# A change to a kernel

A Trainium2 kernel in raw Bass. Each change is traced through the code before it is run; then its result is given, and at the end why.

## The inputs

From the reference program:

~~~python
D_MODEL = 1024
BATCH = 1
SEQ = 128
DEPTH = 2
DEC_BATCH = 1
DEC_SEQ = 256
PAST_LEN = 128
GRID_W = 64
D_CONV = D_MODEL // 4
D_HYENA = D_MODEL // 4
D_ATTN = D_MODEL - D_CONV - D_HYENA
DIFF_DK = 64
N_HEADS = D_ATTN // (2 * DIFF_DK)
DIFF_DV = 2 * DIFF_DK
IN_COLS = 2 * D_CONV + 3 * D_HYENA + 3 * D_ATTN
CONV_WIDTH = 31
SHORT_WIDTH = 3
HYENA_ORDER = 2
HYENA_EMB = 17
HYENA_BANDS = (HYENA_EMB - 1) // 2
HYENA_HIDDEN = 64
HYENA_MIN_DECAY = math.log(1e-2) / 1.5
HYENA_MAX_DECAY = math.log(1e-2) / 0.3
N_EXPERTS = 64
TOP_K = 8
N_GROUPS = 8
TOPK_GROUPS = 4
GROUP_SCORE_TOP = 2
D_EXPERT = 256
D_SHARED = 256
ROUTED_SCALE = 2.5
EXPERT_BLOCK = 128
Q_BLOCK = 128
ROPE_BASE = 10000.0
EPS = 1e-6
N_MOD = 6
kernel_name = 'diff_hymba_flow_step'
~~~

The reference program's inputs, by name, type and shape:

~~~text
x_prompt: float32 [1, 128, 1024]
x_sample: float32 [1, 256, 1024]
cache_k: float32 [1, 2, 4, 128, 128]
cache_v: float32 [1, 2, 4, 128, 128]
c: float32 [1, 1024]
c_ctx: float32 [1024]
w_mod: float32 [2, 1024, 6144]
b_mod: float32 [2, 6144]
g_pre_mix: float32 [2, 1024]
g_post_mix: float32 [2, 1024]
g_pre_ffn: float32 [2, 1024]
g_post_ffn: float32 [2, 1024]
w_in: float32 [2, 1024, 2816]
w_out: float32 [2, 1024, 1024]
conv_w: float32 [2, 31, 256]
conv_b: float32 [2, 256]
conv_ln_g: float32 [2, 256]
conv_ln_b: float32 [2, 256]
hy_short_w: float32 [2, 3, 768]
hy_short_b: float32 [2, 768]
hy_w1: float32 [2, 17, 64]
hy_b1: float32 [2, 64]
hy_w2: float32 [2, 64, 64]
hy_b2: float32 [2, 64]
hy_freq: float32 [2, 64]
hy_w3: float32 [2, 64, 1024]
hy_bias: float32 [2, 2, 256]
lam_q1: float32 [2, 64]
lam_k1: float32 [2, 64]
lam_q2: float32 [2, 64]
lam_k2: float32 [2, 64]
subln_g: float32 [2, 128]
router_w: float32 [2, 1024, 64]
router_b: float32 [2, 64]
exp_w_gate: float32 [2, 64, 1024, 256]
exp_w_up: float32 [2, 64, 1024, 256]
exp_w_down: float32 [2, 64, 256, 1024]
sh_w_gate: float32 [2, 1024, 256]
sh_w_up: float32 [2, 1024, 256]
sh_w_down: float32 [2, 256, 1024]
~~~

## The kernel

This version passes the check below. Parts that the changes do not touch are left out, as marked.

~~~python
import math
from contextlib import ExitStack
import concourse.bass as bass
from concourse import mybir
F32 = mybir.dt.float32
F32R = mybir.dt.float32r
ALU = mybir.AluOpType
ACT = mybir.ActivationFunctionType
AX = mybir.AxisListType.X
P = 128
DM = 1024
KD = DM // P
DEPTH = 2
NT = 3
TOK = NT * P
# ... lines 16 to 22 left out
CAW = CBW - CW + 1
NE = 64
DE = 256
EPS = 1e-6
NMOD = 12
NCH = NMOD + 3 + 3 + 2
SLOTS = 3
CHW = 4096
EXW = 3 * KD * DE
NPC = 6
# ... lines 33 to 57 left out
    def sig(self, ins, sem):
        ins.then_inc(sem, 1)
        self.n[id(sem)] = self.n.get(id(sem), 0) + 1
    def wait(self, sem, back=0):
# ... lines 62 to 66 left out
def build(nc, I, O):
    lam_init = [0.8 - 0.6 * math.exp(-0.3 * l) for l in range(DEPTH)]
    with ExitStack() as ctx:
        def sb(name, shape, dt=F32, c=ctx):
            return c.enter_context(nc.sbuf_tensor(name, shape, dt))
        X = sb("X", [P, NT, DM])
        with ExitStack() as ht:
# ... lines 74 to 81 stand in the diff
        PR = sb("PR", [P, NPAR])
        COND = sb("COND", [P, KD, 2])
        MODC = sb("MODC", [P, 6, KD, 2])
        ASC = sb("ASC", [P, 2, KD, 2])
        GC = sb("GC", [P, 2, KD, 2])
        ST = sb("ST", [P, 64])
        HALF = sb("HALF", [P, 4])
# ... lines 89 to 94 stand in the diff
            RW = sb("RW", [P, 6, RWW], c=mx)
            CO = sb("CO", [P, 6, TOK], c=mx)
            CB = sb("CB", [P, 2, CBW], c=mx)
            CA = sb("CA", [P, 2, CAW], c=mx)
            SG = sb("SG", [P, 2, TOK], c=mx)
            KS = sb("KS", [P, NT, 2, 2, 256], c=mx)
            QT = sb("QT", [P, NH, TOK], c=mx)
            KT = sb("KT", [P, NH, 512], c=mx)
            VC = sb("VC", [P, NH, P], c=mx)
# ... lines 104 to 111 stand in the diff
            WDL = sb("WDL", [P, 2, 2, 512], F32R, c=me)
            EH = sb("EH", [P, 2, KD, P], F32R, c=me)
            EL = sb("EL", [P, 2, KD, P], F32R, c=me)
            AH = sb("AH", [P, 2, P], F32R, c=me)
            AL = sb("AL", [P, 2, P], F32R, c=me)
            SEL_ = sb("SELT", [P, NT, P], F32R, c=me)
            RHE = sb("RHE", [P, NT, 4], F32R, c=me)
            RH = sb("RH", [P, NT, NE, 2], F32R, c=me)
# ... lines 120 to 126 left out
        GSC = RSM[:, 0:24].rearrange("p (t g) -> p t g", t=NT)
        CM1 = RSM[:, 24:88].rearrange("p (i j) -> p i j", i=8)
        CM2 = RSM[:, 88:152].rearrange("p (i j) -> p i j", i=8)
# ... lines 130 to 135 stand in the diff
        PS = [ctx.enter_context(nc.psum_tensor(f"PS{i}", [P, 512], F32)) for i in range(8)]
        def cst(name, rows=P):
            a, b = CONST[name]
            return CST[0:rows, a:b]
        def par(name, rows=P):
            a, b = PAR[name]
            return PR[0:rows, a:b]
        ident = cst("ident")
        CN = CB[:, :, :].rearrange("p a b -> p (a b)")[:, 0:2 * TOK].rearrange("p (c n) -> p c n", c=2)
# ... lines 145 to 151 left out
        FEATS, W1 = PR[64:81, w3a:w3a + TOK], PR[64:81, w3a + TOK:w3a + TOK + 64]
# ... lines 153 to 166 left out
        def piece(q, b):
            if q < 4:
                ks = slice(2 * q, 2 * q + 2)
                return (rawgu[b][:, ks], WGH[:, ks, :].rearrange("p k (w f) -> p k w f", w=2),
                        WGL[:, ks, :].rearrange("p k (w f) -> p k w f", w=2))
            return rawdn[b][:, q - 4], WDH[:, q - 4], WDL[:, q - 4]
        sems = {}
        def sem(name):
            if name not in sems:
                sems[name] = ctx.enter_context(nc.semaphore(name))
            return sems[name]
        const_in, par_in, ctx_in, kv_out, y_out = map(
            sem, ("const_in", "par_in", "ctx_in", "kv_out", "y_out"))
        chunk_in = [sem(f"chunk_in{i}") for i in range(SLOTS)]
        class Mix:
            def __init__(self, l):
# ... lines 183 to 188 stand in the diff
                self.sh_gu = sem(f"sh_gu_{l}")
                self.sh_at = sem(f"sh_at_{l}")
                self.sh_dn = sem(f"sh_dn_{l}")
                self.sh_sig = sem(f"sh_sig_{l}")
                self.sh_a1 = sem(f"sh_a1_{l}")
# ... lines 194 to 217 stand in the diff
             "pe_hid", "pe_filt", "pe_spec", "mod_used", "pe_grow", "pe_hT", "pe_u", "pe_ztr", "pe_zspec",
             "pe_conv", "pe_ln", "pe_qk", "pe_S", "pe_PT", "pe_O", "pe_OT", "pe_y", "pe_rt", "pe_tk",
             "pe_pos"))
        (a_hid, a_spec, a_cond, a_lam, a_grow, a_ss, a_hT, a_u, a_zt, a_ln, a_qk, a_exp, a_PT, a_oss, a_OT,
         a_yss, a_rt, a_tk) = map(sem, (
             "a_hid", "a_spec", "a_cond", "a_lam", "a_grow", "a_ss", "a_hT", "a_u", "a_zt", "a_ln", "a_qk",
             "a_exp", "a_PT", "a_oss", "a_OT", "a_yss", "a_rt", "a_tk"))
        (d_cond, d_fr, d_arg, d_filt, d_mod, d_ms, d_xn, d_hT, d_u, d_cv, d_sc, d_rope, d_ln, d_zs, d_gate,
         d_max, d_P, d_oms, d_on, d_yms, d_x, d_rt, d_tk, d_pos, d_res, d_lam) = map(sem, (
             "d_cond", "d_fr", "d_arg", "d_filt", "d_mod", "d_ms", "d_xn", "d_hT", "d_u", "d_cv", "d_sc",
             "d_rope", "d_ln", "d_zs", "d_gate", "d_max", "d_P", "d_oms", "d_on", "d_yms", "d_x", "d_rt", "d_tk",
             "d_pos", "d_res", "d_lam"))
        p_half, p_pad, p_pow = map(sem, ("p_half", "p_pad", "p_pow"))
        K_FILT, K_MOD, K_AU, K_DU, K_CV, K_SC, K_ROPE, K_LN, K_ZS, K_GATE, K_P, K_RT, K_POS = (
# ... lines 232 to 244 left out
        def _(sp):
            def chunk(l, i):
# ... lines 247 to 249 left out
                elif j < NMOD:
                    sp.wait_ge(mod_used, NMOD * l + j + 1)
                elif j < NMOD + 3:
                    sp.wait_ge(pe_u, 19 * l + min(4 * (j - NMOD + 1), 10))
                else:
                    sp.wait_ge(pe_u, 19 * l + 10 + 3 * (j - NMOD - 2))
                if i < NMOD:
                    src = I["wmod"][l, i]
                elif i < NMOD + 3:
                    src = I["wfm"][l, :, (i - NMOD) * CHW:min((i - NMOD + 1) * CHW, 10 * DM)]
                elif i < NMOD + 6:
                    src = I["wtm"][l, i - NMOD - 3]
                else:
                    src = I["wo"][l, i - NMOD - 6]
                s = i % SLOTS
                sp.dma_start(RING[:, s * CHW:s * CHW + src.shape[-1]], src).then_inc(chunk_in[s], 16)
            def expert(m, b, gate, up, down):
                sp.dma_start(raw[b][:, 0:2048], gate).then_inc(m.raw_in[b], 16)
                sp.dma_start(raw[b][:, 2048:4096], up).then_inc(m.raw_in[b], 16)
# ... lines 269 to 276 stand in the diff
            sp.dma_start(X[:, :, :], I["x"]).then_inc(const_in, 16)
            for l in range(DEPTH):
                for i in range(SLOTS):
                    chunk(l, i)
                if l > 0:
                    sp.wait_ge(d_x, 6 * l)
                sp.dma_start(KT[:, :, P:2 * P], I["ck"][l]).then_inc(ctx_in, 16)
                sp.dma_start(VC[:, :, :], I["cv"][l]).then_inc(ctx_in, 16)
                for i in range(SLOTS, NCH):
                    chunk(l, i)
                for c, out in ((1, "ok"), (2, "ov")):
                    sp.wait_ge(a_u, K_AU * l + au(10 + 3 * c))
                    sp.dma_start(O[out][0, l].rearrange("h s d -> s h d"),
                                 QKV[:, 0, 512 * c:512 * c + 512].rearrange("p (h d) -> p h d", h=NH)).then_inc(kv_out, 16)
                sp.wait_ge(pe_y, 6 * (l + 1))
                m = mixes[l]
                expert(m, 0, I["sh_w_gate"][l].rearrange("(p k) n -> p (k n)", p=P),
                       I["sh_w_up"][l].rearrange("(p k) n -> p (k n)", p=P),
# ... lines 295 to 320 stand in the diff
            own.do(nc.gpsimd.memset(HALF[:, :], -0.5), p_half)
# ... lines 322 to 327 stand in the diff
                own.sig(nc.gpsimd.memset(CB[:, :, :], 0.0), p_pad)
                own.sig(nc.gpsimd.memset(RW[:, :, :], 0.0), p_pad)
                power(d_ms, 2 * l + 1, 3, 3)
                for u in range(NUN):
# ... lines 332 to 337 stand in the diff
            def mod_chunk(l, i):
                s = i % SLOTS
# ... lines 340 to 344 left out
                for k in range(KD):
                    for c in range(4):
                        col = (sec * KD + k) * 2
                        mm = nc.tensor.matmul(PS[0][:, col:col + 2], w[:, c, k, :], COND[:, 4 * hf + c, :],
                                              start=(i == 0 and k == 0 and c == 0), stop=(i == NMOD - 1),
                                              skip_group_check=True)
                mm.then_inc(mod_used, 1)
            def spectra(l, q):
# ... lines 353 to 356 left out
                for part, f in ((0, FA), (1, FB)):
                    if q == 0:
                        w = cst("cf1" if part == 0 else "sf1")
# ... lines 360 to 375 left out
            def to_features(l, r):
                pe.wait_ge(d_xn, 6 * l + 3 * r + 3)
                for k in range(KD):
# ... lines 379 to 383 left out
                    for t in range(NT):
                        dst = PS[4 + k % 2][:, 0:P] if t == 0 else PS[k % 4][:, t * P:(t + 1) * P]
                        mm = nc.tensor.transpose(dst, XNK[:, t, k, :], ident)
# ... lines 387 to 395 left out
            def gate_up(m, q, b):
                for k in (2 * q, 2 * q + 1):
                    nc.tensor.matmul(PS[6][:, :], EH[:, b, k, :], WGH[:, k, :], start=(k == 0), stop=False)
                    nc.tensor.matmul(PS[6][:, :], EH[:, b, k, :], WGL[:, k, :], start=False, stop=False)
                    mm = nc.tensor.matmul(PS[6][:, :], EL[:, b, k, :], WGH[:, k, :], start=False, stop=(k == KD - 1))
                return mm
            def down(hf, dst):
                for j in range(2):
                    nc.tensor.matmul(dst, AH[:, j, :], WDH[:, hf, j, :], start=(j == 0), stop=False)
# ... lines 405 to 410 stand in the diff
                    pe.wait_ge(m.sh_el, t + 1)
                    if t == 0:
                        pe.wait_ge(a_rt, l + 1)
                    for q in range(4):
                        pe.wait_ge(m.w_split, q + 1)
                        mm = gate_up(m, q, t % 2)
                    mm.then_inc(m.sh_gu, 1)
                    if t == 0:
                        pe.wait_ge(d_rt, K_RT * (l + 1))
                        for a in range(NT + 1):
                            n = min(a + 1, NT)
                            for c in range(n):
                                w = cst("before") if c == a else cst("mean")
                                mm = nc.tensor.matmul(PS[7][:, a * NE:(a + 1) * NE], w, SELM[:, c, :],
                                                      start=(c == 0), stop=(c == n - 1))
                        mm.then_inc(pe_pos, 1)
                        pe.wait_ge(d_pos, K_POS * (l + 1))
                    pe.wait_ge(m.sh_act, t + 1)
                    for j in range(2):
                        mm = nc.tensor.transpose(PS[7][:, j * P:(j + 1) * P], ACTV.rearrange("p (q j) -> p j q", j=2)[:, j, :], ident)
# ... lines 431 to 525 stand in the diff
                if l > 0:
                    pe.wait_ge(d_x, 6 * l)
                nc.tensor.matmul(PS[7][0:64, 0:TOK], W1, FEATS, start=True, stop=True).then_inc(pe_hid, 1)
                mod_chunk(l, 0)
                pe.wait_ge(a_hid, 2 * l + 1)
                nc.tensor.matmul(PS[7][0:64, 0:TOK], par("w2", 64), HID[:, 3, :], start=True, stop=True).then_inc(pe_hid, 1)
                mod_chunk(l, 1)
                pe.wait_ge(a_hid, 2 * l + 2)
                for t in range(NT):
# ... lines 535 to 537 left out
                    for half in range(2):
                        mm = nc.tensor.matmul(PS[b + half][:, :], HID[:, 4, t * P:(t + 1) * P],
                                              par("w3", 64)[:, half * 512:(half + 1) * 512], start=True, stop=True)
# ... lines 541 to 594 left out
                for o in range(2):
# ... lines 596 to 605 left out
                    for q in range(NT):
                        for part in range(2):
                            dst = PS[q][:, part * 256:(part + 1) * 256]
# ... lines 609 to 632 left out
                for i in range(NUN + 2):
# ... lines 634 to 664 left out
                    if i >= 2:
# ... lines 666 to 669 left out
                        nc.tensor.transpose(PS[6][:, 0:P], ON[:, u % 2, :], ident).then_inc(pe_OT, 1)
# ... lines 671 to 693 left out
                for t in range(NT):
                    for hf in range(2):
# ... lines 696 to 698 left out
                        mm.then_inc(pe_tk, 1)
                mixture_pe(l)
        @block.scalar
        def _(act):
            own = Own(act)
            sc = nc.scalar
# ... lines 705 to 717 left out
            def features(l, r):
                for k in range(KD):
                    act.wait_ge(pe_hT, 8 * (2 * l + r) + k + 1)
                    own.sig(sc.activation(HT[:, k, 0:P], PS[4 + k % 2][:, 0:P], ACT.Identity,
                                          bias=MODC[:, 3 * r, k, 0:1], scale=ASC[:, r, k, 0:1]), a_hT)
            def y_squares(l, r, ready):
                for t in range(NT):
                    for hf in range(2):
                        ready(t, hf)
                        own.sig(sc.activation(SCR[:, 0:512], PS[2 * t + hf][:, :], ACT.Square,
                                              accum_out=ST[:, 6 + 2 * t + hf:7 + 2 * t + hf]), a_yss)
                        own.wait(a_yss)
            def mixture_act(l):
                m = mixes[l]
                def raws(b, n):
                    act.wait_ge(m.raw_in[b], n)
                def rnd(q, b):
                    src, high, _ = piece(q, b)
                    sc.activation(high, src, ACT.Copy).then_inc(m.w_round, 1)
                def tokens(t):
                    if t == 2:
                        act.wait_ge(m.sh_gu, 1)
                    sc.activation(EH[:, t % 2, :, :], HT[:, :, t * P:(t + 1) * P], ACT.Copy).then_inc(m.sh_eh, 1)
                own.wait(a_hT)
                tokens(0)
                raws(0, 48)
# ... lines 744 to 752 stand in the diff
                for t in range(NT):
                    act.wait_ge(m.sh_gu, t + 1)
                    if t == 0:
                        act.wait_ge(d_pos, K_POS * (l + 1))
                    else:
                        act.wait_ge(m.sh_a1, t)
                    sc.activation(SGM, PS[6][:, 0:DE], ACT.Sigmoid).then_inc(m.sh_sig, 1)
                    if t == 0:
                        tokens(2)
                    act.wait_ge(m.sh_at, t + 1)
                    if t > 0:
# ... lines 764 to 787 stand in the diff
                        if hf == 0 and prev:
                            act.wait_ge(m.sc_done, E)
                        sc.activation(YH[:, hf * 512:(hf + 1) * 512], PS[6 + hf][:, :], ACT.Copy).then_inc(m.a_y, 1)
                        if nxt:
                            rnd(4 + hf, b)
                def a_round(E0, half):
# ... lines 794 to 801 stand in the diff
                        step(2 * i + E0, 0, 48 * i + (48 * half + 96))
                        step(2 * i + (E0 + 1), 1, 48 * i + (48 * half + 96))
                    step(E0 + (NE - 2), 0, 48 * half + (48 * (NE // 2 - 1) + 96))
                    step(E0 + (NE - 1), 1, None, nxt=False)
                    act.wait_ge(m.sc_done, E0 + NE)
                act.wait_ge(m.sh_dn, NT)
                a_round(0, 0)
                with act.If(rounds > 1):
                    with act.Fori(1, rounds) as r:
                        a_round(NE * r, NE // 2 * r)
            act.wait_ge(const_in, 32)
            own.sig(sc.activation(COND[:, :, :].rearrange("p k c -> p (k c)"), cst("cond"), ACT.Sigmoid), a_cond)
            for l in range(DEPTH):
                act.wait_ge(par_in, 16 * (l + 1))
                squares(l, 0)
                for n in range(2):
                    act.wait_ge(d_arg, 8 * l + 4 * (n + 1))
                    own.sig(sc.activation(HID[:, 3 + n, :], HID[:, 2, :], ACT.Sin, scale=2 * math.pi), a_hid)
                act.wait_ge(d_fr, 5 * (l + 1))
                own.sig(sc.activation(ST[:, 34:36], ST[:, 32:34], ACT.Exp), a_lam)
# ... lines 822 to 890 left out
                def y_ready(t, hf):
# ... lines 892 to 904 left out
        def _(dve):
# ... lines 906 to 919 left out
            def residual(l, r):
# ... lines 921 to 926 left out
                for t in range(NT):
                    c = 0 if t == 0 else 1
                    for hf in range(2):
                        cols = slice(hf * 512, (hf + 1) * 512)
# ... lines 931 to 962 left out
            def slots(l):
                for c in range(NT):
                    w = WTOK[:, c, :]
                    do(v.tensor_copy(RH[:, c, :, 0], w), d_pos)
                    do(v.tensor_tensor(RH[:, c, :, 1], w, RH[:, c, :, 0].bitcast(F32), ALU.subtract), d_pos)
                    do(v.tensor_copy(RHE[:, c, 2:3], cst("tokid")[:, c:c + 1]), d_pos)
                    do(v.tensor_scalar(RHE[:, c, 3:4], cst("tokid")[:, c:c + 1], 0.0, None, ALU.mult), d_pos)
                dve.wait_ge(pe_pos, l + 1)
                before = PS[7][:, 0:NT * NE].rearrange("p (t e) -> p t e", t=NT)
                do(v.scalar_tensor_tensor(out=POS, in0=before, scalar=256.0, in1=SELM, op0=ALU.mult, op1=ALU.mult), d_pos)
                do(v.tensor_tensor(POS, POS, SELM, ALU.add), d_pos)
                do(v.tensor_scalar(POS, POS, -1.0, None, ALU.add), d_pos)
                do(v.tensor_reduce(RSM[:, 190:191], PS[7][:, NT * NE:(NT + 1) * NE], AX, ALU.max), d_pos)
                do(v.tensor_scalar(RSM[:, 191:192], RSM[:, 190:191], P / 256.0, 1.0, ALU.is_gt, ALU.add), d_pos)
                do(v.tensor_scalar(RSM[:, 192:193], RSM[:, 190:191], 2 * P / 256.0, RSM[:, 191:192], ALU.is_gt, ALU.add), d_pos)
                do(v.tensor_copy(NRD[:, :], RSM[:, 192:193]), d_pos)
            def mixture_dve(l):
                m = mixes[l]
                def split(n, q, b):
                    dve.wait_ge(m.w_round, n)
                    src, high, low = piece(q, b)
                    v.tensor_tensor(low, src, high.bitcast(F32), ALU.subtract).then_inc(m.w_split, 1)
                def tokens(t):
                    dve.wait_ge(m.sh_eh, t + 1)
                    v.tensor_tensor(EL[:, t % 2, :, :], HT[:, :, t * P:(t + 1) * P], EH[:, t % 2, :, :].bitcast(F32),
                                    ALU.subtract).then_inc(m.sh_el, 1)
                dve.wait_ge(kv_out, 32 * (l + 1))
# ... lines 990 to 1001 stand in the diff
                slots(l)
                for t in range(NT):
# ... lines 1004 to 1008 left out
                        tokens(2)
                    dve.wait_ge(m.sh_ah, t + 1)
# ... lines 1011 to 1076 stand in the diff
                               cst("cond"), ALU.mult), d_cond)
            for l in range(DEPTH):
                dve.wait_ge(par_in, 16 * (l + 1))
# ... lines 1080 to 1084 left out
                do(v.tensor_reduce(ST[:, 32:34], FW[:, 0:P].rearrange("p (a b) -> p a b", a=2), AX, ALU.add), d_fr)
                for n in range(2):
# ... lines 1087 to 1089 left out
                    do(v.tensor_scalar(HID[:, 0, :], PS[7][0:64, 0:TOK], FRS[:, 0:1], FRS[:, 1 + n:2 + n], ALU.mult, ALU.add), d_arg)
                    do(v.tensor_scalar(HID[:, 1, :], HID[:, 0, :], MAGIC, -MAGIC, ALU.add, ALU.add), d_arg)
                    do(v.tensor_tensor(HID[:, 2, :], HID[:, 0, :], HID[:, 1, :], ALU.subtract), d_arg)
                    do(v.tensor_scalar(HID[:, 2, :], HID[:, 2, :], 0.4999999, -0.4999999, ALU.min, ALU.max), d_arg)
                dve.wait_ge(a_lam, l + 1)
                do(v.tensor_scalar(ST[:, 36:37], ST[:, 34:35], ST[:, 35:36], lam_init[l], ALU.subtract, ALU.add), d_lam)
                win = cst("win").rearrange("p (t n) -> p t n", t=NT)
                win0 = cst("win0").rearrange("p (t n) -> p t n", t=NT)
# ... lines 1098 to 1125 left out
                for w in range(CW):
                    for c in range(2):
                        src = CB[:, c, w:w + CAW]
# ... lines 1129 to 1140 left out
                for w in range(3):
                    for c in range(6):
                        for first, n, off in ((0, P, 0), (P, 256, P + 1)):
                            src = RW[:, c, off + w:off + w + n]
                            dst = CO[:, c, first:first + n]
# ... lines 1146 to 1148 left out
                                sig(v.tensor_scalar(dst, src, sw[:, c, 0:1], par("sb")[:, c:c + 1], ALU.mult, ALU.add), d_sc)
# ... lines 1150 to 1189 left out
                def z_gate(o):
                    for c in range(2):
# ... lines 1192 to 1195 left out
                        dst = z if o == 0 else YT[:, 2 + c, :]
# ... lines 1197 to 1249 left out
def _constants():
    import numpy as np
    c = {"ident": np.eye(P), "mean": np.full((P, P), 1.0 / 256), "tri": np.tile((np.arange(8)[None] < np.arange(8)[:, None]).reshape(1, 64), (P, 1))}
# ... lines 1253 to 1273 left out
    c["iota"] = np.tile(np.arange(TOK), (P, 1))
# ... lines 1275 to 1277 left out
    pos = np.arange(256)
# ... lines 1279 to 1344 left out
~~~

## The check

Each version is built for the chip and then run in the instruction-level simulator with its race detector on. The run must end, and the outputs must be finite and agree with the reference within bounds. A version can fail by a data race, a semaphore race, a deadlock, NaN or inf, wrong values, a read of memory that it has not written, or a refusal by the build. The simulator fills memory that was never written with NaN and refuses most reads of bytes that still belong to an earlier tile. The race detector takes semaphore waits and drains, with what follows from them, as order. Queue order serves between TensorE's matmuls and transposes, except in the row-tile case below; on another engine it does not order a compute instruction's write after an earlier compute instruction's read, whatever the distance. It also counts as data races, when nothing orders them, two engines on one PSUM bank and 32-partition quadrant, reads included; two matmuls from different row tiles of one tiling mode into one bank and quadrant; and two Pool instructions in which different Q7 cores both read or both write the same 16 partitions, the cores being counted from each operand's start partition. A wait on an engine's compute instruction covers its earlier compute instructions. Most reads of SBUF or PSUM bytes last written under another tensor's name are refused, padding included.

## Change 1, to the kernel above

~~~diff
--- before.py
+++ after.py
@@ -74,8 +74,8 @@
             HT = sb("HT", [P, KD, TOK], c=ht)
         YH = sb("YH", [P, DM], F32R)
         YL = sb("YL", [P, DM], F32R)
-        SCAT = sb("SCAT", [P, TOK], F32R)
-        sb("FILL", [P, KD * TOK - 2 * DM - TOK])
+        SCAT = sb("SCAT", [P, 2, TOK], F32R)
+        sb("unused", [P, KD * TOK - 2 * DM - 2 * TOK])
         RING = sb("RING", [P, SLOTS * CHW])
         GROW = sb("GROW", [P, 2, DM])
         CST = sb("CST", [P, NCONST])
@@ -89,6 +89,9 @@
         SCR = sb("SCR", [P, 1088])
         RSM = sb("RSM", [P, 200])
         NRD = sb("NRD", [P, 1], mybir.dt.int32)
+        IDX = sb("IDX", [P, 2], mybir.dt.int32)
+        h_rows = nc.dram_tensor("h_rows", [TOK, DM], F32, kind="Internal").ap()
+        PASSED = sb("PASSED", [1, 32])
         with ExitStack() as mx:
             QKV = sb("QKV", [P, NT, 3 * 512], c=mx)
             YT = sb("YT", [P, 8, TOK], c=mx)
@@ -104,8 +107,8 @@
             YS = sb("YS", [P, NT, 2, 256], c=mx)
             ON = sb("ON", [P, 2, P], c=mx)
         with ExitStack() as me:
-            TH = sb("TH", [P, NT, KD, P], F32R, c=me)
-            TL = sb("TL", [P, NT, KD, P], F32R, c=me)
+            HTOK = sb("HTOK", [P, NT, DM], c=me)
+            XG = sb("XG", [P, 2, DM], c=me)
             WGH = sb("WGH", [P, KD, 512], F32R, c=me)
             WGL = sb("WGL", [P, KD, 512], F32R, c=me)
             WDH = sb("WDH", [P, 2, 2, 512], F32R, c=me)
@@ -130,6 +133,7 @@
         RNK, PEN, TOP = RSM[:, 152:160], RSM[:, 160:168], RSM[:, 168:176]
         SUM = RSM[:, 176:178]
         LST = RSM[:, 180:188].rearrange("p (b c) -> p b c", b=2)
+        PCOL = RSM[:, 194:197]
         POS = RS3
         ACTV = SCR[:, 192:448]
         SGM = SCR[:, 448:704]
@@ -183,6 +187,7 @@
                 self.raw_in = [sem(f"raw_in{b}_{l}") for b in range(2)]
                 self.w_round = sem(f"w_round_{l}")
                 self.w_split = sem(f"w_split_{l}")
+                self.w_split4 = sem(f"w_split4_{l}")
                 self.pe_piece = sem(f"pe_piece_{l}")
                 self.sh_eh = sem(f"sh_eh_{l}")
                 self.sh_el = sem(f"sh_el_{l}")
@@ -194,24 +199,28 @@
                 self.sh_act = sem(f"sh_act_{l}")
                 self.sh_ah = sem(f"sh_ah_{l}")
                 self.sh_al = sem(f"sh_al_{l}")
-                self.d_sel = sem(f"d_sel_{l}")
-                self.pe_fill = sem(f"pe_fill_{l}")
-                self.ev_fill = sem(f"ev_fill_{l}")
+                self.h_out = sem(f"h_out_{l}")
+                self.p_shift = sem(f"p_shift_{l}")
+                self.p_rhe = sem(f"p_rhe_{l}")
+                self.p_sel = sem(f"p_sel_{l}")
+                self.p_scat = sem(f"p_scat_{l}")
+                self.rows_in = [sem(f"rows_in{b}_{l}") for b in range(2)]
                 self.pe_list = sem(f"pe_list_{l}")
-                self.pe_at = sem(f"pe_at_{l}")
+                self.d_lcp = sem(f"d_lcp_{l}")
+                self.d_lw = sem(f"d_lw_{l}")
+                self.d_list = sem(f"d_list_{l}")
+                self.pe_rows = sem(f"pe_rows_{l}")
+                self.a_eh = sem(f"a_eh_{l}")
+                self.d_el = sem(f"d_el_{l}")
                 self.a_sig = sem(f"a_sig_{l}")
                 self.d_a1 = sem(f"d_a1_{l}")
                 self.d_act = sem(f"d_act_{l}")
+                self.pe_at = sem(f"pe_at_{l}")
                 self.a_h = sem(f"a_h_{l}")
                 self.d_al = sem(f"d_al_{l}")
-                self.d_list = sem(f"d_list_{l}")
-                self.d_scat = sem(f"d_scat_{l}")
                 self.a_y = sem(f"a_y_{l}")
                 self.y_ready = sem(f"y_ready_{l}")
                 self.sc_done = sem(f"sc_done_{l}")
-                self.d_shift = sem(f"d_shift_{l}")
-                self.d_rhe = sem(f"d_rhe_{l}")
-                self.d_lcp = sem(f"d_lcp_{l}")
         mixes = [Mix(l) for l in range(DEPTH)]
         (pe_hid, pe_filt, pe_spec, mod_used, pe_grow, pe_hT, pe_u, pe_ztr, pe_zspec, pe_conv, pe_ln, pe_qk,
          pe_S, pe_PT, pe_O, pe_OT, pe_y, pe_rt, pe_tk, pe_pos) = map(sem, (
@@ -269,8 +278,9 @@
                 sp.dma_start(raw[b][:, 4096:6144], down).then_inc(m.raw_in[b], 16)
             def row(w, l, e):
                 return w[l, bass.ds(e, 1)].rearrange("a (p k) n -> p (a k n)", p=P)
-            def routed(m, l, e, b, seen):
-                sp.wait_ge(m.w_split, seen)
+            def routed(m, l, e, b, before):
+                sp.wait_ge(m.w_split, (NPC - 1) * before)
+                sp.wait_ge(m.w_split4, before)
                 expert(m, b, row(I["exp_w_gate"], l, e), row(I["exp_w_up"], l, e), row(I["exp_w_down"], l, e))
             sp.dma_start(CST[:, :], I["consts"]).then_inc(const_in, 16)
             sp.dma_start(PR[:, :], I["par"][0]).then_inc(par_in, 16)
@@ -295,26 +305,33 @@
                        I["sh_w_down"][l].rearrange("(p k) n -> p (k n)", p=P))
                 sp.wait_ge(m.w_split, 1)
                 expert(m, 1, row(I["exp_w_gate"], l, 0), row(I["exp_w_up"], l, 0), row(I["exp_w_down"], l, 0))
+                for t in range(NT):
+                    sp.wait_ge(a_tk, 3 * l + t + 1)
+                    sp.wait_ge(d_tk, 3 * l + t + 1)
+                    sp.dma_start(h_rows[t * P:(t + 1) * P], HTOK[:, t, :]).then_inc(m.h_out, 16)
+                routed(m, l, 1, 0, 1)
                 sp.wait_ge(d_pos, K_POS * (l + 1))
                 if l + 1 < DEPTH:
                     sp.dma_start(PR[:, :], I["par"][l + 1]).then_inc(par_in, 16)
-                routed(m, l, 1, 0, NPC)
                 rounds = sp.value_load(NRD[0:1, 0:1], min_val=1, max_val=NT)
                 with sp.Fori(0, NE // 2 - 1) as i:
-                    routed(m, l, 2 * i + 2, 1, 12 * i + 2 * NPC)
-                    routed(m, l, 2 * i + 3, 0, 12 * i + 3 * NPC)
+                    routed(m, l, 2 * i + 2, 1, 2 * i + 2)
+                    routed(m, l, 2 * i + 3, 0, 2 * i + 3)
                 with sp.If(rounds > 1):
                     with sp.Fori(1, rounds) as r:
                         with sp.Fori(0, NE // 2) as i:
-                            routed(m, l, 2 * i, 1, r * (NE * NPC) + 12 * i)
-                            routed(m, l, 2 * i + 1, 0, r * (NE * NPC) + (12 * i + NPC))
-                sp.wait_ge(m.w_split, rounds * (NE * NPC) + NPC)
+                            routed(m, l, 2 * i, 1, r * NE + 2 * i)
+                            routed(m, l, 2 * i + 1, 0, r * NE + (2 * i + 1))
+                sp.wait_ge(m.w_split, rounds * (NE * (NPC - 1)) + (NPC - 1))
+                sp.wait_ge(m.w_split4, rounds * NE + 1)
             for t in range(NT):
                 sp.wait_ge(d_x, 6 * (DEPTH - 1) + 4 + t)
                 dst = O["op"][0] if t == 0 else O["os"][0, (t - 1) * P:t * P]
                 sp.dma_start(dst, X[:, t, :]).then_inc(y_out, 16)
             sp.wait_ge(y_out, 16 * NT)
             sp.wait_ge(kv_out, 32 * DEPTH)
+            for m in mixes:
+                sp.wait_ge(m.h_out, 16 * NT)
         @block.gpsimd
         def _(pool):
             own = Own(pool)
@@ -322,6 +339,70 @@
             def power(src_ready, n, a, w):
                 pool.wait_ge(src_ready, n)
                 own.sig(nc.gpsimd.tensor_tensor(ST[:, a + w:a + 2 * w], ST[:, a:a + w], HALF[:, 0:w], ALU.pow), p_pow)
+            def mixture_pool(l):
+                m = mixes[l]
+                passed = [0]
+                def after(sem, n):
+                    pool.wait_ge(sem, n)
+                    c = passed[0] = (passed[0] + 1) % PASSED.shape[1]
+                    nc.gpsimd.tensor_tensor(PASSED[:, c:c + 1], HALF[0:1, 0:1], HALF[0:1, 0:1], ALU.mult)
+                def split(E, b):
+                    after(m.w_round, NPC * E + (NPC + 5))
+                    src, high, low = piece(4, b)
+                    nc.gpsimd.tensor_tensor(low, src, high.bitcast(F32), ALU.subtract).then_inc(m.w_split4, 1)
+                def select(E, e, free=True):
+                    if free:
+                        after(m.pe_list, E)
+                    weight = RH[:, :, bass.ds(e, 1), :].bitcast(F32).rearrange("p t a c -> p (t a) c")
+                    nc.gpsimd.tensor_copy(RHE[:, :, 0:2], weight)
+                    nc.gpsimd.tensor_copy(PCOL, POS[:, :, bass.ds(e, 1)].rearrange("p t a -> p (t a)")).then_inc(m.p_rhe, 1)
+                    after(m.p_rhe, E + 1)
+                    for t in range(NT):
+                        nc.gpsimd.tensor_scalar(SEL_[:, t, :], cst("iota")[:, 0:P], PCOL[:, t:t + 1], None,
+                                                ALU.is_equal).then_inc(m.p_sel, 1)
+                def gather(E, b, free=True):
+                    after(m.d_list, E + 1)
+                    if free:
+                        after(m.pe_rows, 2 * E - 2)
+                    pool.indirect_dma_start(XG[:, b, :], None, h_rows,
+                                            bass.IndirectOffsetOnAxis(ap=IDX[:, b:b + 1], axis=0)).then_inc(m.rows_in[b], 16)
+                def step(E, e, b, prev=True, nxt=True, nxt2=True):
+                    if nxt2:
+                        select(E + 2, e + 2)
+                    if prev:
+                        after(m.sc_done, E - 1)
+                    after(m.d_list, E + 1)
+                    nc.gpsimd.tensor_scalar(SCAT[:, b, :], cst("iota"), LST[:, b, 3:4], None, ALU.is_equal).then_inc(m.p_scat, 1)
+                    if nxt2:
+                        gather(E + 2, b)
+                    if nxt:
+                        split(E + 1, b)
+                def a_round(E0, first):
+                    if first:
+                        split(E0 - 1, 0)
+                    select(E0, 0, free=not first)
+                    if first:
+                        pool.wait_ge(m.h_out, 16 * NT)
+                    gather(E0, 0, free=not first)
+                    select(E0 + 1, 1)
+                    gather(E0 + 1, 1, free=not first)
+                    split(E0, 1)
+                    step(E0, 0, 0, prev=False)
+                    step(E0 + 1, 1, 1, prev=False)
+                    with pool.Fori(1, NE // 2 - 1) as i:
+                        step(2 * i + E0, 2 * i, 0)
+                        step(2 * i + (E0 + 1), 2 * i + 1, 1)
+                    step(E0 + (NE - 2), NE - 2, 0, nxt2=False)
+                    step(E0 + (NE - 1), NE - 1, 1, nxt=False, nxt2=False)
+                    after(m.sc_done, E0 + NE)
+                pool.wait_ge(d_pos, K_POS * (l + 1))
+                rounds = pool.value_load(NRD[0:1, 0:1], min_val=1, max_val=NT)
+                a_round(0, True)
+                with pool.If(rounds > 1):
+                    with pool.Fori(1, rounds) as r:
+                        nc.gpsimd.tensor_scalar(POS, POS, -float(P), None, ALU.add).then_inc(m.p_shift, 1)
+                        after(m.p_shift, r)
+                        a_round(NE * r, False)
             for l in range(DEPTH):
                 if l > 0:
                     pool.wait_ge(d_x, 6 * l)
@@ -332,6 +413,7 @@
                     power(d_oms, NUN * l + u + 1, 24 + 2 * (u % 2), 1)
                 power(d_yms, 4 * l + 2, 12, 3)
                 power(d_ms, 2 * l + 2, 3, 3)
+                mixture_pool(l)
                 power(d_yms, 4 * l + 4, 12, 3)
         @block.tensor
         def _(pe):
@@ -405,6 +487,11 @@
                     nc.tensor.matmul(dst, AH[:, j, :], WDL[:, hf, j, :], start=False, stop=False)
                     mm = nc.tensor.matmul(dst, AL[:, j, :], WDH[:, hf, j, :], start=False, stop=(j == 1))
                 return mm
+            def split_down(m, E, hf):
+                if hf == 0:
+                    pe.wait_ge(m.w_split4, E + 2)
+                else:
+                    pe.wait_ge(m.w_split, (NPC - 1) * E + 2 * (NPC - 1))
             def mixture_pe(l):
                 m = mixes[l]
                 for t in range(NT):
@@ -431,95 +518,91 @@
                     mm.then_inc(m.sh_at, 1)
                     pe.wait_ge(m.sh_al, t + 1)
                     if t == 0:
-                        pe.wait_ge(a_tk, 6 * (l + 1))
-                        pe.wait_ge(d_tk, 6 * (l + 1))
+                        pe.wait_ge(a_tk, 3 * (l + 1))
+                        pe.wait_ge(d_tk, 3 * (l + 1))
                     for hf in range(2):
-                        pe.wait_ge(m.w_split, 5 + hf)
+                        split_down(m, -1, hf)
                         mm = down(hf, PS[2 * t + hf][:, :])
                     mm.then_inc(m.sh_dn, 1)
                 rounds = pe.value_load(NRD[0:1, 0:1], min_val=1, max_val=NT)
-                def fill(E, g, b, free):
-                    if g == 0:
-                        pe.wait_ge(m.d_sel, E + 1)
-                        free()
+                def rows(E, h, b, n):
+                    if h == 0:
+                        pe.wait_ge(m.rows_in[b], n)
                     else:
-                        pe.wait_ge(m.ev_fill, 4 * E + g)
-                    src = TH if g % 2 == 0 else TL
+                        pe.wait_ge(m.a_eh, 2 * E + 1)
+                        pe.wait_ge(m.d_el, 2 * E + 1)
                     for c in range(4):
-                        k = 4 * (g // 2) + c
-                        for t in range(NT):
-                            mm = nc.tensor.matmul(PS[7][:, c * P:(c + 1) * P], src[:, t, k, :], SEL_[:, t, :],
-                                                  start=(t == 0), stop=(t == NT - 1))
-                    mm.then_inc(m.pe_fill, 1)
+                        k = 4 * h + c
+                        mm = nc.tensor.transpose(PS[7][:, c * P:(c + 1) * P], XG[:, b, k * P:(k + 1) * P], ident)
+                    mm.then_inc(m.pe_rows, 1)
                 def lists(E):
+                    pe.wait_ge(m.p_sel, NT * E + NT)
                     for t in range(NT):
                         mm = nc.tensor.matmul(PS[7][:, 256:260], SEL_[:, t, :], RHE[:, t, :], start=(t == 0), stop=(t == NT - 1))
                     mm.then_inc(m.pe_list, 1)
-                def scatter(E, tiles):
+                def scatter(E, b, tiles):
                     if 0 in tiles:
                         pe.wait_ge(m.y_ready, 2 * E + 2)
-                        pe.wait_ge(m.d_scat, E + 1)
+                        pe.wait_ge(m.p_scat, E + 1)
                     for t in tiles:
                         for hf in range(2):
                             cols = slice(hf * 512, (hf + 1) * 512)
-                            nc.tensor.matmul(PS[2 * t + hf][:, :], SCAT[:, t * P:(t + 1) * P], YH[:, cols], start=False, stop=False,
-                                             skip_group_check=True)
-                            mm = nc.tensor.matmul(PS[2 * t + hf][:, :], SCAT[:, t * P:(t + 1) * P], YL[:, cols], start=False, stop=True,
-                                                  skip_group_check=True)
+                            w = SCAT[:, b, t * P:(t + 1) * P]
+                            nc.tensor.matmul(PS[2 * t + hf][:, :], w, YH[:, cols], start=False, stop=False, skip_group_check=True)
+                            mm = nc.tensor.matmul(PS[2 * t + hf][:, :], w, YL[:, cols], start=False, stop=True, skip_group_check=True)
                     if NT - 1 in tiles:
                         mm.then_inc(m.sc_done, 1)
-                def step(E, b, prev=True, nxt=True):
-                    def free():
-                        if prev:
-                            pe.wait_ge(m.y_ready, 2 * E)
-                        else:
-                            pe.wait_ge(m.d_list, E + 1)
+                def step(E, b, n, prev=True, nxt=True, nxt2=True):
                     if prev:
                         pe.wait_ge(m.y_ready, 2 * E - 1)
                     for q in range(4):
-                        pe.wait_ge(m.w_split, NPC * E + (NPC + 1 + q))
-                        pe.wait_ge(m.ev_fill, 4 * E + (2 if q < 2 else 4))
+                        pe.wait_ge(m.w_split, (NPC - 1) * E + (NPC + q))
+                        if q in (0, 2):
+                            pe.wait_ge(m.a_eh, 2 * E + (q // 2 + 1))
+                            pe.wait_ge(m.d_el, 2 * E + (q // 2 + 1))
                         gate_up(m, q, b).then_inc(m.pe_piece, 1)
-                        if nxt:
-                            fill(E + 1, q, 1 - b, free)
+                        if q == 1 and prev:
+                            pe.wait_ge(m.y_ready, 2 * E)
+                        if q in (1, 2) and nxt:
+                            rows(E + 1, q - 1, 1 - b, n)
                     if prev:
-                        scatter(E - 1, (0, 1))
+                        scatter(E - 1, 1 - b, (0, 1))
                     pe.wait_ge(m.d_act, E + 1)
                     if nxt:
-                        pe.wait_ge(m.ev_fill, 4 * E + 8)
-                    elif prev:
-                        pe.wait_ge(m.y_ready, 2 * E)
+                        pe.wait_ge(m.a_eh, 2 * E + 4)
+                        pe.wait_ge(m.d_el, 2 * E + 4)
+                    if nxt2:
+                        lists(E + 2)
                     for j in range(2):
                         mm = nc.tensor.transpose(PS[7][:, j * P:(j + 1) * P], ACTV.rearrange("p (q j) -> p j q", j=2)[:, j, :], ident)
                     mm.then_inc(m.pe_at, 1)
-                    if nxt:
-                        lists(E + 1)
                     if prev:
-                        scatter(E - 1, (2,))
+                        scatter(E - 1, 1 - b, (2,))
                     pe.wait_ge(m.d_al, E + 1)
                     for hf in range(2):
-                        pe.wait_ge(m.w_split, NPC * E + (NPC + 5 + hf))
-                        if hf == 1 and nxt:
-                            pe.wait_ge(m.d_list, E + 2)
+                        split_down(m, E, hf)
+                        if hf == 1 and nxt2:
+                            pe.wait_ge(m.d_list, E + 3)
                         down(hf, PS[6 + hf][:, :]).then_inc(m.pe_piece, 1)
-                def a_round(E0):
-                    fill(E0, 0, 0, lambda: None)
-                    for g in range(1, 4):
-                        fill(E0, g, 0, None)
-                    pe.wait_ge(m.ev_fill, 4 * E0 + 4)
+                def a_round(E0, half):
                     lists(E0)
-                    step(E0, 0, prev=False)
-                    step(E0 + 1, 1)
+                    pe.wait_ge(m.d_list, E0 + 1)
+                    lists(E0 + 1)
+                    pe.wait_ge(m.d_list, E0 + 2)
+                    rows(E0, 0, 0, 16 * half + 16)
+                    rows(E0, 1, 0, None)
+                    step(E0, 0, 16 * half + 16, prev=False)
+                    step(E0 + 1, 1, 16 * half + 32)
                     with pe.Fori(1, NE // 2 - 1) as i:
-                        step(2 * i + E0, 0)
-                        step(2 * i + (E0 + 1), 1)
-                    step(E0 + (NE - 2), 0)
-                    step(E0 + (NE - 1), 1, nxt=False)
-                    scatter(E0 + (NE - 1), (0, 1, 2))
-                a_round(0)
+                        step(2 * i + E0, 0, 16 * i + (16 * half + 16))
+                        step(2 * i + (E0 + 1), 1, 16 * i + (16 * half + 32))
+                    step(E0 + (NE - 2), 0, 16 * half + 8 * NE, nxt2=False)
+                    step(E0 + (NE - 1), 1, None, nxt=False, nxt2=False)
+                    scatter(E0 + (NE - 1), 1, (0, 1, 2))
+                a_round(0, 0)
                 with pe.If(rounds > 1):
                     with pe.Fori(1, rounds) as r:
-                        a_round(NE * r)
+                        a_round(NE * r, NE // 2 * r)
             for l in range(DEPTH):
                 pe.wait_ge(const_in, 32)
                 pe.wait_ge(par_in, 16 * (l + 1))
@@ -744,9 +827,9 @@
                 rnd(0, 0)
                 rnd(1, 0)
                 for n in range(6):
-                    act.wait_ge(pe_tk, 6 * l + n + 1)
-                    own.sig(sc.activation(TH[:, n // 2, 4 * (n % 2):4 * (n % 2) + 4, :].rearrange("p k q -> p (k q)"),
-                                          PS[n][:, :], ACT.Copy), a_tk)
+                    if n % 2 == 0:
+                        act.wait_ge(pe_tk, 6 * l + n + 1)
+                        own.sig(sc.activation(HTOK[:, n // 2, 0:512], PS[n][:, :], ACT.Copy), a_tk)
                     if n < 4:
                         rnd(2 + n, 0)
                 tokens(1)
@@ -764,24 +847,23 @@
                         act.wait_ge(m.sh_dn, t)
                     sc.activation(AH[:, :, :].rearrange("p j s -> p (j s)"), PS[7][:, 0:DE], ACT.Copy).then_inc(m.sh_ah, 1)
                 rounds = act.value_load(NRD[0:1, 0:1], min_val=1, max_val=NT)
-                def ev(E, g, b):
-                    act.wait_ge(m.pe_fill, 4 * E + (g + 1))
-                    dst = (EH if g % 2 == 0 else EL)[:, b, 4 * (g // 2):4 * (g // 2) + 4, :]
-                    sc.activation(dst.rearrange("p k s -> p (k s)"), PS[7][:, :], ACT.Copy).then_inc(m.ev_fill, 1)
+                def rows(E, h, b):
+                    act.wait_ge(m.pe_rows, 2 * E + (h + 1))
+                    sc.activation(EH[:, b, 4 * h:4 * h + 4, :].rearrange("p k s -> p (k s)"), PS[7][:, :],
+                                  ACT.Copy).then_inc(m.a_eh, 1)
                 def step(E, b, raw_n, prev=True, nxt=True):
                     for q in range(4):
+                        if nxt and q == 0:
+                            raws(b, raw_n)
+                        if q == 3 or nxt:
+                            act.wait_ge(m.pe_piece, NPC * E + (q + 1))
                         if q == 3:
-                            act.wait_ge(m.pe_piece, NPC * E + 4)
                             sc.activation(SGM, PS[6][:, 0:DE], ACT.Sigmoid).then_inc(m.a_sig, 1)
                         if nxt:
-                            ev(E + 1, q, 1 - b)
-                            if q == 0:
-                                raws(b, raw_n)
-                            act.wait_ge(m.pe_piece, NPC * E + (q + 1))
+                            if q in (2, 3):
+                                rows(E + 1, q - 2, 1 - b)
                             rnd(q, b)
                     act.wait_ge(m.pe_at, E + 1)
-                    if nxt:
-                        act.wait_ge(m.pe_list, E + 2)
                     sc.activation(AH[:, :, :].rearrange("p j s -> p (j s)"), PS[7][:, 0:DE], ACT.Copy).then_inc(m.a_h, 1)
                     for hf in range(2):
                         act.wait_ge(m.pe_piece, NPC * E + (5 + hf))
@@ -794,8 +876,8 @@
                     raws(1, 48 * half + 48)
                     for q in range(NPC):
                         rnd(q, 1)
-                    for g in range(4):
-                        ev(E0, g, 0)
+                    for h in range(2):
+                        rows(E0, h, 0)
                     step(E0, 0, 48 * half + 96, prev=False)
                     step(E0 + 1, 1, 48 * half + 96)
                     with act.Fori(1, NE // 2 - 1) as i:
@@ -990,12 +1072,10 @@
                 tokens(0)
                 split(1, 0, 0)
                 split(2, 1, 0)
-                for n in range(6):
-                    dve.wait_ge(a_tk, 6 * l + n + 1)
-                    dst = [x[:, n // 2, 4 * (n % 2):4 * (n % 2) + 4, :].rearrange("p k q -> p (k q)") for x in (TL, TH)]
-                    sig(v.tensor_tensor(dst[0], PS[n][:, :], dst[1].bitcast(F32), ALU.subtract), d_tk)
-                    if n < 4:
-                        split(3 + n, 2 + n, 0)
+                for t in range(NT):
+                    dve.wait_ge(pe_tk, 6 * l + 2 * t + 2)
+                    sig(v.tensor_copy(HTOK[:, t, 512:1024], PS[2 * t + 1][:, :]), d_tk)
+                    split(3 + t + t // 2, 2 + t + t // 2, 0)
                 tokens(1)
                 dve.wait_ge(a_rt, l + 1)
                 route()
@@ -1011,66 +1091,61 @@
                     v.tensor_tensor(AL[:, :, :].rearrange("p j s -> p (j s)"), PS[7][:, 0:DE],
                                     AH[:, :, :].rearrange("p j s -> p (j s)").bitcast(F32), ALU.subtract).then_inc(m.sh_al, 1)
                 rounds = dve.value_load(NRD[0:1, 0:1], min_val=1, max_val=NT)
-                def select(E, e, free):
-                    if free:
-                        dve.wait_ge(m.pe_list, E)
-                    pos = POS[:, :, bass.ds(e, 1)].to_broadcast([P, NT, P])
-                    slot = cst("iota")[:, 0:P].unsqueeze(1).to_broadcast([P, NT, P])
-                    v.tensor_copy(RHE[:, :, 0:2], RH[:, :, bass.ds(e, 1), :].bitcast(F32).rearrange("p t a c -> p (t a) c")).then_inc(m.d_rhe, 1)
-                    dve.wait_ge(m.d_rhe, E + 1)
-                    v.tensor_tensor(SEL_[:, :, :], slot, pos, ALU.is_equal).then_inc(m.d_sel, 1)
-                def lst(E, b):
+                def rows(E, h, b):
+                    dve.wait_ge(m.a_eh, 2 * E + (h + 1))
+                    high, low = [x[:, b, 4 * h:4 * h + 4, :].rearrange("p k s -> p (k s)") for x in (EH, EL)]
+                    v.tensor_tensor(low, PS[7][:, :], high.bitcast(F32), ALU.subtract).then_inc(m.d_el, 1)
+                def lst(E, b, old=True):
                     dve.wait_ge(m.pe_list, E + 1)
+                    if old:
+                        dve.wait_ge(m.p_scat, E - 1)
                     v.tensor_copy(LST[:, b, 1:4], PS[7][:, 256:259]).then_inc(m.d_lcp, 1)
                     dve.wait_ge(m.d_lcp, E + 1)
-                    v.tensor_tensor(LST[:, b, 0:1], LST[:, b, 1:2], LST[:, b, 2:3], ALU.add).then_inc(m.d_list, 1)
-                def step(E, e, b, prev=True, nxt=True, nxt2=True):
+                    v.tensor_tensor(LST[:, b, 0:1], LST[:, b, 1:2], LST[:, b, 2:3], ALU.add).then_inc(m.d_lw, 1)
+                    v.tensor_copy(IDX[:, b:b + 1], LST[:, b, 3:4]).then_inc(m.d_list, 1)
+                def step(E, b, nxt=True, nxt2=True):
                     for q in range(4):
                         if q == 3:
                             dve.wait_ge(m.a_sig, E + 1)
-                            dve.wait_ge(m.d_list, E + 1)
+                            dve.wait_ge(m.d_lw, E + 1)
                             v.scalar_tensor_tensor(out=ACTV, in0=PS[6][:, 0:DE], scalar=LST[:, b, 0:1], in1=SGM,
                                                    op0=ALU.mult, op1=ALU.mult).then_inc(m.d_a1, 1)
                             dve.wait_ge(m.d_a1, E + 1)
                             v.tensor_tensor(ACTV, PS[6][:, DE:2 * DE], ACTV, ALU.mult).then_inc(m.d_act, 1)
                         if nxt:
+                            if q in (2, 3):
+                                rows(E + 1, q - 2, 1 - b)
                             split(NPC * E + (2 * NPC + q + 1), q, b)
                     dve.wait_ge(m.a_h, E + 1)
                     v.tensor_tensor(AL[:, :, :].rearrange("p j s -> p (j s)"), PS[7][:, 0:DE],
                                     AH[:, :, :].rearrange("p j s -> p (j s)").bitcast(F32), ALU.subtract).then_inc(m.d_al, 1)
-                    if nxt:
-                        lst(E + 1, 1 - b)
                     if nxt2:
-                        select(E + 2, e + 2, True)
-                    if prev:
-                        dve.wait_ge(m.sc_done, E)
-                    v.tensor_scalar(SCAT[:, :], cst("iota"), LST[:, b, 3:4], None, ALU.is_equal).then_inc(m.d_scat, 1)
+                        lst(E + 2, b)
                     for hf in range(2):
                         dve.wait_ge(m.a_y, 2 * E + (hf + 1))
                         v.tensor_tensor(YL[:, hf * 512:(hf + 1) * 512], PS[6 + hf][:, :],
                                         YH[:, hf * 512:(hf + 1) * 512].bitcast(F32), ALU.subtract).then_inc(m.y_ready, 1)
-                        if nxt:
-                            split(NPC * E + (2 * NPC + 5 + hf), 4 + hf, b)
-                def a_round(E0):
-                    select(E0, 0, False)
-                    for q in range(NPC):
+                    if nxt:
+                        split(NPC * E + (2 * NPC + 6), 5, b)
+                def a_round(E0, first):
+                    for e in range(2):
+                        lst(E0 + e, e, old=not first)
+                    for q in (0, 1, 2, 3, 5):
                         split(NPC * E0 + (NPC + q + 1), q, 1)
-                    lst(E0, 0)
-                    select(E0 + 1, 1, True)
-                    step(E0, 0, 0, prev=False)
-                    step(E0 + 1, 1, 1)
+                    for h in range(2):
+                        rows(E0, h, 0)
+                    step(E0, 0)
+                    step(E0 + 1, 1)
                     with dve.Fori(1, NE // 2 - 1) as i:
-                        step(2 * i + E0, 2 * i, 0)
-                        step(2 * i + (E0 + 1), 2 * i + 1, 1)
-                    step(E0 + (NE - 2), NE - 2, 0, nxt2=False)
-                    step(E0 + (NE - 1), NE - 1, 1, nxt=False, nxt2=False)
+                        step(2 * i + E0, 0)
+                        step(2 * i + (E0 + 1), 1)
+                    step(E0 + (NE - 2), 0, nxt2=False)
+                    step(E0 + (NE - 1), 1, nxt=False, nxt2=False)
                     dve.wait_ge(m.sc_done, E0 + NE)
-                a_round(0)
+                a_round(0, True)
                 with dve.If(rounds > 1):
                     with dve.Fori(1, rounds) as r:
-                        v.tensor_scalar(POS, POS, -float(P), None, ALU.add).then_inc(m.d_shift, 1)
-                        dve.wait_ge(m.d_shift, r)
-                        a_round(NE * r)
+                        a_round(NE * r, False)
             dve.wait_ge(const_in, 32)
             dve.wait_ge(a_cond, 1)
             do(v.tensor_tensor(COND[:, :, :].rearrange("p k c -> p (k c)"), COND[:, :, :].rearrange("p k c -> p (k c)"),
~~~

### Trace

1. The hunks in order.
 - SCAT gets two slots and the filler shrinks.
 - IDX, h_rows (DRAM) and PASSED are new.
 - TH/TL become HTOK [P,3,1024] and XG [P,2,1024].
 - PCOL is RSM 194:197.
 - Semaphores are added for rows, lists, Pool work and `w_split4`.
 - SP stores HTOK to h_rows and counts raw buffers by five DVE splits plus one Pool split.
 - Pool gains select, gather, SCAT and the piece-4 split.
 - PE replaces the `fill` matmuls by `rows` transposes in PS[7].
 - ACT and DVE read those transposes for EH and EL, and DVE makes lists two experts ahead.

2. Filler: 8·384 = 3072 words. Now 2048 + 768 + 256 = 3072, the same as before. HTOK is 3072 words and XG 2048, so WGH moves down by 1024 words and the total does not grow. WGH now starts at word 5120 of the region, over YT (words 4608 to 7680). Are YT's reads over? `raws(0, 48)` needs DMAs that SP issues after `pe_y` 6(l+1). Closed for the reads that `pe_y` counts; the later reads of XN, a view of YT, are over by ACT's wait for `pe_hT` 16(l+1) before mixture_act.

3. HTOK lies over QKV, and the kv store reads words 512..1535. DVE writes 512..1023 after its `kv_out` wait. ACT writes 1024..1535 at n=2, after `pe_tk` 6l+3, the same bytes and wait as the old TH write. PS reads are ACT on banks 0, 2, 4 and DVE on 1, 3, 5. PE waits for a_tk and d_tk at 3(l+1), which matches three increments each. No bank is shared.

4. h_rows: SP stores tile t after a_tk and d_tk reach 3l+t+1. Pool waits h_out 48 before the first gather, so the rows are written before they are read. Row layout is k·128+q, and `rows` transposes XG columns k·128 onward, giving the EH layout [p,k,s].

5. Split counts. Shared: DVE splits pieces 0, 1, 2, 3, 5, so w_split = 5. Pool waits `NPC * E + (NPC + 5)` at E=-1, which is 5, the round of piece 4. PE `split_down(m,-1,·)` waits w_split4 ≥ 1 and w_split ≥ 5. For SP, e=1 uses before=1, e=2 before=2, e=3 before=3; in round r, e=0 uses 64r. Each is the count of sets needed to free that raw buffer. The final 320·rounds+5 and 64·rounds+1 agree.

6. Could Pool's late piece-4 split deadlock? Pool waits d_pos, whose last increment follows `pe_pos`, and PE issues that before the shared down. The split needs only w_round 5. No cycle.

7. Select, list and gather at E=0: select(0) gives p_sel 3; PE list 0 gives pe_list 1; DVE gives d_list 1; gather(0) starts. select(1) waits pe_list 1, and gather(1) waits d_list 2. Middle trip, step E: select(E+2) waits pe_list E+2; PE lists(E+2) waits p_sel 3E+9; DVE lst waits pe_list E+3 and p_scat E+1; gather(E+2) waits d_list E+3 and pe_rows 2E+2. Every one of these comes from earlier work or the same step without a cycle. The last two steps drop nxt2 together on Pool, PE and DVE.

8. IDX[b] is rewritten in lst(E+2) after pe_list E+3, which follows rows(E), and that waited for gather E's completion. SCAT[b] for E waits sc_done E-1, the scatter of E-2. PCOL and RHE are rewritten after pe_list, which follows p_sel. All guarded. Pool's reads of its own results wait p_rhe first; both copies and all operands are SBUF, legal for Pool. The PASSED columns are rewritten with waits between, within a round on Pool's own p_rhe. An empty slot yields index 0, a valid row, with weight 0.

9. PS[7] in the steady state. rows(E+1,0) at q=1 waits `y_ready` 2E, the last read of PS[7] for expert E-1. rows(E+1,1) at q=2 waits a_eh and d_el at 2E+3. The lists then wait a_eh and d_el at 2E+4. Down hf 1 waits d_al and d_list E+3. Covered.

10. PS[7] at the head of a round: what protects it when prev=False? PE runs `rows(E0, 0, ...)`, then `rows(E0, 1, 0, None)`, which waits a_eh 1 and d_el 1 (E0=0) and overwrites PS[7][:,0:512], giving pe_rows 2. Then `step(0, 0, 16, prev=False)`:
 - q=0 waits w_split 6, a_eh 1, d_el 1;
 - q=1 waits w_split 7 only, as `if q in (0, 2)` excludes it;
 - `if q == 1 and prev` is false;
 - rows(1,0,1,16) waits rows_in[1] ≥ 16, then transposes into PS[7][:,0:512].
 The waits for a_eh 2 and d_el 2 stand only at q=2, later in program order.

11. Does another wait imply those reads? ACT's rows(0,1) reads PS[7] after pe_rows 2 and gives a_eh 2; DVE then reads the same bank and gives d_el 2. w_split 7 comes from DVE's split loop, which stands before its rows calls, so it covers neither read. rows_in[1] 16 comes from gather(1), whose waits are d_list 2 and h_out, both before pe_rows 2. PE's earlier waits reach only a_eh 1 and d_el 1. Nothing orders PE's write of PS[7] after the ACT and DVE reads of expert 0's second half. The removed code had `pe.wait_ge(m.ev_fill, 4 * E0 + 4)` here.

12. PE's queue order does not help against another engine. The Trainium skill's PSUM page says TensorE writing a bank and quadrant while ScalarE or VectorE reads it is a collision, and that such reads return wrong data. The same gap recurs at every round's head: gather(E0+1) waits only pe_rows 2E0, still before rows(E0,1).

13. Weighing: counts, layouts and the Pool chain hold, and no deadlock or build refusal shows. The unordered PS[7] overwrite occurs in the first routed expert of layer 0 and does not depend on data. The race detector should report it, before final values matter. The forecast is a data race on PSUM bank 7.

Verdict before the run: it fails with a data race (chance of passing: 4 in 100).

### Result

The version failed with a data race.

~~~text
PsumBankConflict: PSUM bank conflict (core 0): Activation READ(PS7) and the earlier PE WRITE(PS7) both use PSUM bank 7, partitions 0-31, and nothing orders them: the earlier instruction is PE instruction #1059 and engine Activation is only synchronized with PE instructions through #1043.
Prior Instruction I-2716 :  PE Matmult out=[dt.float32@PS7_set+384:[[512, 128], [1, 128]]] in=[dt.float32@CST_set:[[5075, 128], [1, 128]], dt.float32@XG_set+1408:[[2048, 128], [1, 128]]] start_tensor_calc=True stop_tensor_calc=True is_transpose=True tile_size=(128, 128) tile_position=(0, 0)  update:S[pe_rows_0]++1
Current Instruction I-6941 : ACT Activation wait:S[pe_rows_0]>=2 out=[dt.float32r@EH_set+512:[[2048, 128], [1, 512]]] in=[dt.float32@PS7_set:[[512, 128], [1, 512]], 0, 1, 0] func=ActivationFunctionType.Copy  update:S[a_eh_0]++1
~~~

## Trying a fix

Steps 10 and 11 found this. PE #1059 is the fourth transpose of `rows(1, 0, ...)` (`XG_set+1408` = 1024 + 384); ACT's `S[pe_rows_0]>=2` read covers PE only through #1043, before twelve `gate_up` matmuls and four transposes. The head of each round needs both readers' second counts.

~~~diff
--- before.py
+++ after.py
@@ -592,4 +592,6 @@
                     rows(E0, 0, 0, 16 * half + 16)
                     rows(E0, 1, 0, None)
+                    pe.wait_ge(m.a_eh, 2 * E0 + 2)
+                    pe.wait_ge(m.d_el, 2 * E0 + 2)
                     step(E0, 0, 16 * half + 16, prev=False)
                     step(E0 + 1, 1, 16 * half + 32)
~~~

PE now passes the second half of expert E0 only after ACT and DVE have read bank 7, in every round. Both reads precede their engines' first step and need only rows, lists and splits already under way, so no cycle arises. Counts, space and later waits stay as they were. The main risk is a fault in the new Pool work, gather or left-out lines that this early report hid. Chance of passing: 81 in 100.

The patched version passed the check.

The run confirms the two added waits at the head of the rounds it reached. They cure the fault, though the patched version was not run on a chip. They give up an overlap: the first expert's `gate_up` at q=0 and q=1 now follows the second-half reads. The waits could stand before `rows(E + 1, 0, ...)` instead. "Need only rows, lists and splits" is false: ACT first runs `raws(1, 48 * half + 48)` and six `rnd(q, 1)`.

## Why change 1 failed

The deciding rule is in the check's text and in the Trainium skill's PSUM page: engines on one bank and quadrant must be ordered. Before the change, PE's wait for all four `ev_fill` counts protected the head of a round. On a chip the results can be wrong (not run): by that page colliding readers mostly get wrong data, and even without a collision, late readers would take expert 1's rows for expert 0's.

The trace in hindsight. The forecast before the first run was right. Step 10 decided it by running `prev=False` through q=1, and step 11 excluded `w_split` and `rows_in[1]` as cover. The message names only ACT's read; the DVE read in step 11 is exposed by the same gap, and the patched version waits for `d_el` as well. Steps 5, 7 and 9 hold in their counts, and the passing run showed no second fault.

To carry over. When a buffer's reuse is guarded by waits conditional on `prev` or on a loop index, run the first step of each round with those conditions false, and list which reads the producer's waits cover, directly or through what other waits imply, before it overwrites the buffer.
